# A change to a kernel

A Trainium2 kernel in raw Bass. Each change is traced through the code before it is run; then its result is given, and at the end why.

## The inputs

From the reference program:

~~~python
D_MODEL = 1024
BATCH = 1
SEQ = 1024
DEPTH = 1
HEAD_DIM = 64
MIX_WIDTH = D_MODEL
RWKV_WIDTH = 3 * D_MODEL // 8
LRU_WIDTH = D_MODEL // 4
SBA_WIDTH = MIX_WIDTH - RWKV_WIDTH - LRU_WIDTH
RWKV_HEADS = RWKV_WIDTH // HEAD_DIM
LRU_BLOCKS = LRU_WIDTH // HEAD_DIM
SBA_HEADS = SBA_WIDTH // HEAD_DIM
DECAY_RANK = 64
ICLR_RANK = 64
GATE_RANK = 128
RWKV_GN_EPS = 64e-5
CONV_WIDTH = 4
LRU_C = 8.0
SBA_BLOCK = 128
RWKV_COLS = 3 * RWKV_WIDTH + DECAY_RANK + ICLR_RANK + GATE_RANK
LRU_COLS = 2 * LRU_WIDTH
SBA_COLS = 3 * SBA_WIDTH
IN_COLS = RWKV_COLS + LRU_COLS + SBA_COLS
N_EXPERTS = 16
N_GROUPS = 4
EXPERTS_PER_GROUP = N_EXPERTS // N_GROUPS
TOP_K = 2
D_EXPERT = 512
MOE_BLOCK = 256
ALPHA = (2.0 * DEPTH) ** 0.25
BETA = (8.0 * DEPTH) ** -0.25
LN_EPS = 1e-5
RMS_EPS = 1e-6
kernel_name = 'hymba_rwkv7_rglru_stickbreak_grouped_moe'
~~~

The reference program's inputs, by name, type and shape:

~~~text
x: float32 [1, 1024, 1024]
w_in: float32 [1, 1024, 3072]
shift_mu: float32 [1, 1408]
rwkv_w0: float32 [1, 384]
rwkv_w_up: float32 [1, 64, 384]
rwkv_a0: float32 [1, 384]
rwkv_a_up: float32 [1, 64, 384]
rwkv_g_up: float32 [1, 128, 384]
rwkv_k_k: float32 [1, 384]
rwkv_k_a: float32 [1, 384]
rwkv_r_k: float32 [1, 384]
rwkv_ln_g: float32 [1, 384]
rwkv_ln_b: float32 [1, 384]
lru_conv_w: float32 [1, 4, 256]
lru_conv_b: float32 [1, 256]
lru_wa: float32 [1, 4, 64, 64]
lru_ba: float32 [1, 256]
lru_wx: float32 [1, 4, 64, 64]
lru_bx: float32 [1, 256]
lru_lambda: float32 [1, 256]
lru_norm_g: float32 [1, 256]
sba_norm_g: float32 [1, 384]
w_out: float32 [1, 1024, 1024]
ln1_g: float32 [1, 1024]
ln1_b: float32 [1, 1024]
ln2_g: float32 [1, 1024]
ln2_b: float32 [1, 1024]
router_w: float32 [1024, 16]
router_b: float32 [16]
exp_w_gate: float32 [1, 16, 1024, 512]
exp_w_up: float32 [1, 16, 1024, 512]
exp_w_down: float32 [1, 16, 512, 1024]
~~~

## The kernel

This version passes the check below. Parts that the changes do not touch are left out, as marked.

~~~python
import math
from contextlib import ExitStack
import concourse.bass as bass
from concourse import mybir
F32 = mybir.dt.float32
BF16 = mybir.dt.bfloat16
I32 = mybir.dt.int32
U32 = mybir.dt.uint32
U8 = mybir.dt.uint8
ALU = mybir.AluOpType
ACT = mybir.ActivationFunctionType
AX = mybir.AxisListType
D = 1024
S = 1024
P = 128
NT = S // P
KT = D // P
RW_W, LRU_W, SBA_W = 384, 256, 384
HD = 64
C = 64
NPAIR = RW_W // P
RW_T, LRU_T, SBA_T = 11, 4, 6
# ... lines 23 to 26 left out
HB = 512
E_N, E_G, G_E, E_F = 16, 4, 4, 512
# ... lines 29 to 33 left out
ROWS = S + P
NPE = E_N // 2
MAXR = 2 * S // C + NPE
def wait(e, sem, v):
    if v > 0:
        e.wait_ge(sem, v)
def layer_kernel(nc, t, out):
    ctx = ExitStack()
    with ctx:
        def sb(name, shape, dt=F32):
            return ctx.enter_context(nc.sbuf_tensor(name, shape, dt))
        def sem(name):
            return ctx.enter_context(nc.semaphore(name))
        ident = sb("ident", [P, P])
# ... lines 48 to 54 left out
        restart = sb("restart", [P, S], BF16)
# ... lines 56 to 60 left out
        pc = sb("pc", [P, NPAIR, S // C])
        carry = sb("carry", [P, 2])
        RK = sb("RK", [P, RW_T + 6, S])
        RW = RK[:, 0:RW_T, :]
        KB = RK[:, RW_T:RW_T + 6, :]
        YT = sb("YT", [P, KT, S])
        SQ = sb("SQ", [P, 9, S])
        XS = sb("XS", [P, 12, S])
        TT = sb("TT", [P, 3, S])
        SV = SQ[:, 6:9, :].rearrange("p a b -> p (a b)").rearrange("p (n c) -> p n c", c=SBA_W)
# ... lines 71 to 85 left out
        PS = [ctx.enter_context(nc.psum_tensor(f"PS{i}", [P, 2 * HB], F32)) for i in range(4)]
# ... lines 87 to 91 left out
        s_x = [sem(f"x_or_sums_loaded{i}") for i in range(NT)]
# ... lines 93 to 119 left out
        s_acc, s_put, s_gc = sem("sums_initialized"), sem("scatter_tokens_picked"), sem("block_gate_picked")
        s_hot, s_idp, s_idx, s_x1d = [sem(x) for x in ("dispatch_one_hots", "tokens_in_psum", "block_tokens", "x1_stored")]
        s_pick = sem("block_tokens_picked")
        s_third = [sem(f"weight_thirds_loaded{k}") for k in range(5)]
        s_xg, s_xgp, s_ta, s_td = sem("block_rows"), sem("block_transposed"), sem("xgT_act"), sem("xgT_dve")
        s_g1, s_u1, s_si, s_hd = sem("gate_in_psum"), sem("up_in_psum"), sem("silu_done"), sem("hidden_done")
        s_htp, s_htd, s_y1 = sem("hidden_transposed"), sem("hiddenT_copied"), sem("down_in_psum")
        s_hd2, s_htp2, s_hta = sem("hidden_done_2"), sem("hidden_transposed_2"), sem("hiddenT_copied_2_act")
        s_ya, s_yd, s_ys = sem("y_act"), sem("y_dve"), sem("y_stored")
        s_tick = [sem("sp_passed_wait"), sem("pool_passed_wait")]
# ... lines 130 to 135 stand in the diff
        s_bd, s_ba, s_bt, s_bo = sem("attn_dve"), sem("attn_act"), sem("attnT_copied"), sem("attn_out_copied")
        s_ns = sem("head_squares_act")
        s_na, s_np, s_nd = sem("head_norm_act"), sem("head_norm_pe"), sem("head_norm_dve")
        s_fm, s_fg, s_fq = [sem(f"rwkv_norm_{x}_in_psum") for x in ("means", "gates", "squares")]
        s_f1d, s_f2d, s_f3d, s_f4d = [sem(f"rwkv_norm_{x}") for x in ("centered", "scaled", "biased", "gated")]
        s_fa, s_fb, s_wo2 = sem("rwkv_norm_squared"), sem("rwkv_norm_root"), sem("w_out_late_loaded")
# ... lines 142 to 145 left out
        def proj_sp(e):
            for ct in range(CT):
                if ct >= 4:
                    wait(e, s_pp, ct - 3)
                e.dma_start(XS[:, 8 + ct % 4, :], t["w_in"][ct]).then_inc(s_w[ct % 4], 16)
                if ct < 2:
                    for kt in range(0, 1) if ct == 0 else range(1, KT):
                        e.dma_start(XS[:, kt, :], t["xT"][kt]).then_inc(s_x[kt], 16)
            for k in range(1, 4):
                wait(e, s_pp, CT - 4 + k)
                e.dma_start(XS[:, 8 + k, :], t["w_v"][:, (k - 1) * S:k * S]).then_inc(s_w[k], 16)
        FIRST_PAIR, PAIRS, WHOLE = 2, 6, 2
        XSUM = [SQ[:, 2 * i:2 * i + 2, :].rearrange("p a b -> p (a b)").rearrange("p (k c) -> p k c", k=4) for i in range(4)]
        XQ = {(j, k): XS[:, 4 * j:4 * j + 4, k * HB:(k + 1) * HB] for j in range(2) for k in range(2)}
        WSUM = YT[:, 0:3, :].rearrange("p a b -> p (a b)").rearrange("p (s i c) -> p s i c", s=2, i=3)
        def weights_of(p):
            n = FIRST_PAIR + 2 * p
            a, b = [XS[:, 8 + (n + i) % 4, :] for i in range(2)]
            s1, s2, s4 = [WSUM[:, p % 2, i, :] for i in range(3)]
            return n, a[:, 0:HB], a[:, HB:S], b[:, 0:HB], b[:, HB:S], s1, s2, s4
        def pair_rows(p):
            n = FIRST_PAIR + 2 * p
            return (YT[:, 3 + n, :], YT[:, 4 + n, :]) if n < LRU_T else (YT[:, 7, :], TT[:, 2, :])
        def x_sums(e):
            for kt in range(KT):
                wait(e, s_x[kt], 16)
            e.tensor_tensor(XSUM[0], XQ[0, 1], XQ[0, 0], ALU.subtract).then_inc(s_ts, 1)
            wait(e, s_ts, 1)
            e.tensor_tensor(XSUM[1], XQ[1, 1], XSUM[0], ALU.subtract).then_inc(s_ts, 1)
            e.tensor_tensor(XSUM[2], XQ[1, 1], XQ[0, 1], ALU.subtract).then_inc(s_ts, 1)
            wait(e, s_ts, 2)
            e.tensor_tensor(XSUM[3], XQ[1, 0], XSUM[1], ALU.subtract).then_inc(s_ts, 1)
        def weight_sums(e, p):
# ... lines 179 to 185 left out
            e.tensor_tensor(s2, s1, a1, ALU.subtract).then_inc(s_ss, 1)
            wait(e, s_ss, 4 * p + 2)
            e.tensor_tensor(b1, a1, b1, ALU.subtract).then_inc(s_ss, 1)
            e.tensor_tensor(s4, a2, s2, ALU.subtract).then_inc(s_ss, 1)
# ... lines 190 to 220 left out
        def pair_act(e, p, after):
# ... lines 222 to 225 left out
            e.copy(A[:, 0:HB], quarter(p, 0)).then_inc(s_me, 1)
            after(n)
            after(n + 1)
            if r >= 0:
                wait(e, s_derived, 1)
                wait(e, s_md, 7 * (p + 1))
                for i, x in enumerate((A, B)):
                    e.activation(RW[:, r + i, :], x, ACT.Identity, scale=v1(V_NMU + r + i)).then_inc(s_pa, 1)
        def pair_dve(e, p, after):
# ... lines 235 to 242 left out
            add(A[:, HB:S], 1, A[:, 0:HB])
# ... lines 244 to 248 left out
            add(B[:, 0:HB], 3, A[:, HB:S])
            wait(e, s_mp, 5 * p + 5)
            wait(e, s_md, d0 + 3)
            add(B[:, HB:S], 4, B[:, 0:HB])
            add(A[:, HB:S], 4, A[:, HB:S])
# ... lines 254 to 258 left out
            add(A[:, HB:S], 6, A[:, HB:S])
            if r >= 0:
                for i, x in enumerate((A, B)):
                    wait(e, s_pa, r + i + 1)
                    e.scalar_tensor_tensor(RW[:, r + i, 1:S], x[:, 0:S - 1], v1(V_MU + r + i), RW[:, r + i, 1:S],
# ... lines 264 to 277 left out
        def first_pe(e):
            for kt in range(KT):
                wait(e, s_x[kt], 16)
                for n in range(2):
                    if kt == 0:
                        wait(e, s_w[n], 16)
                    for half in range(2):
                        m = e.matmul(PS[n][:, half * HB:(half + 1) * HB], XS[:, 8 + n, kt * P:(kt + 1) * P],
                                     XS[:, kt, half * HB:(half + 1) * HB], start=kt == 0, stop=kt == KT - 1)
                    if kt == KT - 1:
                        m.then_inc(s_pp, 1)
        def proj_pe(e, n):
            proj_free(e, n)
            acc = PS[n % 2]
            if n < CT:
                wait(e, s_w[n % 4], 16 * (n // 4 + 1))
                for half in range(2):
                    if half and paired(n - 2):
                        wait(e, s_md, 7 * PAIRS)
                    for kt in range(KT):
                        m = e.matmul(acc[:, half * HB:(half + 1) * HB], XS[:, 8 + n % 4, kt * P:(kt + 1) * P],
                                     XS[:, kt, half * HB:(half + 1) * HB], start=kt == 0, stop=kt == KT - 1)
# ... lines 300 to 309 left out
        def proj_act(e, n):
            wait(e, s_pp, n + 1)
            if n < LRU_T:
                e.copy(YT[:, 3 + n, :], PS[n % 2][:, :]).then_inc(s_pe, 1)
            elif n < RW_END:
                r = n - LRU_T
                wait(e, s_derived, 1)
                e.activation(RW[:, r, :], PS[n % 2][:, :], ACT.Identity, scale=v1(V_NMU + r)).then_inc(s_pa, 1)
            elif n < RW_END + NPAIR:
                e.mul(SQ[:, n - RW_END, :], PS[n % 2][:, :], HD ** -0.5).then_inc(s_pe, 1)
            elif n < CT:
                e.copy(SQ[:, n - RW_END, :], PS[n % 2][:, :]).then_inc(s_pe, 1)
            else:
                e.copy(SV[:, n - CT, :], PS[n % 2][:, 0:SBA_W]).then_inc(s_pe, 1)
# ... lines 324 to 328 left out
        def exp_ln(e):
            e.preload_act_table_set("natural_log_exp_and_others")
# ... lines 331 to 335 left out
            def step(ins):
                ins.then_inc(s_ld[u], 1)
                n[0] += 1
                return n[0]
# ... lines 340 to 379 left out
        def lru_act(e, u, part):
            A, B, Cc, Dd, G, X = lru_bufs(u)
            if part == 0:
# ... lines 383 to 388 left out
                e.activation(B, B, ACT.Tanh, scale=0.7978845608028654).then_inc(s_la, 1)
# ... lines 390 to 398 left out
                e.activation(B, Cc, ACT.Tanh, scale=v1(V_C + u)).then_inc(s_la, 1)
                return
            if part == 2:
                wait(e, s_lp, u * LP + 3)
                wait(e, s_la, u * LA + 10)
                e.activation(B, PS[2][:, :], ACT.Ln, scale=1.0 / HD, bias=consts[:, 0:1]).then_inc(s_la, 1)
                wait(e, s_la, u * LA + 11)
                e.activation(B, B, ACT.Exp, scale=-0.5).then_inc(s_la, 1)
# ... lines 407 to 409 left out
            e.activation(Cc, Cc, ACT.Exp, scale=v1(V_NC + u)).then_inc(s_la, 1)
# ... lines 411 to 414 left out
            e.activation(X, B, ACT.Ln, scale=2.0).then_inc(s_la, 1)
            wait(e, s_ld[u], 10)
            wait(e, s_la, u * LA + 8)
            e.activation(A, A, ACT.Exp, scale=0.5).then_inc(s_la, 1)
# ... lines 419 to 451 left out
        def rw_act(e, g, part):
            T1, T2, T3, K, B, Y, r, k, v = rw_bufs(g)
            a0, d0, p0 = g * RA + 1, g * RD, g * RP
            if part == 0:
# ... lines 456 to 467 left out
                e.activation(Y, k, ACT.Square, scale=v1(V_KK + g)).then_inc(s_ra, 1)
                return
            if part == 2:
                wait(e, s_rd, d0 + 7)
                wait(e, s_ra, a0 + 6)
                e.activation(T3, T2, ACT.Exp, scale=-DECAY).then_inc(s_ra, 1)
                wait(e, s_ra, a0 + 7)
                e.activation(T2, T2, ACT.Exp, scale=DECAY).then_inc(s_ra, 1)
# ... lines 476 to 479 left out
            e.activation(Y, Y, ACT.Ln, scale=2.0 ** 16).then_inc(s_ra, 1)
            wait(e, s_ra, a0 + 4)
            e.activation(Y, Y, ACT.Exp, scale=-0.5, bias=consts[:, 1:2]).then_inc(s_ra, 1)
            wait(e, s_rd, d0 + 3)
            wait(e, s_ra, a0 + 5)
            e.activation(T1, T1, ACT.Exp, scale=-DECAY).then_inc(s_ra, 1)
# ... lines 486 to 489 left out
            def step(ins):
                ins.then_inc(s_rd, 1)
                n[0] += 1
# ... lines 493 to 554 left out
        def masks_pool(e):
# ... lines 556 to 564 left out
            for dst, src in const_loads:
                e.dma_start(dst, src).then_inc(s_const, 16)
# ... lines 567 to 569 left out
            def step(ins):
                ins.then_inc(s_own, 1)
                n[0] += 1
                e.wait_ge(s_own, n[0])
# ... lines 574 to 608 left out
        def lam_act(e):
# ... lines 610 to 613 left out
            e.activation(a, a, ACT.Exp, scale=-1.0).then_inc(s_lamc, 1)
# ... lines 615 to 647 left out
        def mats_pool(e):
# ... lines 649 to 655 left out
            for b in range(NB):
# ... lines 657 to 671 left out
                e.tensor_copy(KS[DIAG[1], 1, :], KB[DIAG[1], 1, tk]).then_inc(s_mo, 1)
# ... lines 673 to 823 left out
        def mats_act(e, b):
            yield
            def rows(g, bank):
                wait(e, s_pk, 3 * b + g + 1)
                e.copy(BUF[:, g, KK:KKC + 1, :], RB(bank).rearrange("p (k c) -> p k c", k=4)).then_inc(s_tok, 1)
            def level(lv):
                wait(e, s_pm, b * NM1 + lv)
                e.copy(blocks(M1), spread(PS[2 + lv % 2])).then_inc(s_m1, 1)
# ... lines 832 to 849 left out
            e.copy(JG[:, :, :], PS[3][:, :].rearrange("p (c x) -> p c x", c=2)[:, :, 0:2 * GC]).then_inc(s_wy, 1)
            yield
            wait(e, s_pj, b + 1)
            e.copy(JG[:, :, :], PS[3][:, :].rearrange("p (c x) -> p c x", c=2)[:, :, 0:2 * GC]).then_inc(s_jg, 1)
# ... lines 854 to 938 left out
        def rnorm_root(e, j):
            g, t, O, Y, x, bank, squares = item(j)
            wait(e, s_fq, j + 1)
            e.activation(x, squares, ACT.Ln, scale=1.0 / HD, bias=consts[:, 2:3]).then_inc(s_fb, 1)
            wait(e, s_fb, 2 * j + 1)
            e.activation(x, x, ACT.Exp, scale=-0.5).then_inc(s_fb, 1)
# ... lines 945 to 967 left out
        two = lambda x: x.rearrange("p (h c) -> p h c", h=2)
# ... lines 969 to 972 left out
        heads = [(hh, slice(hh * HD, (hh + 1) * HD)) for hh in range(2)]
        def sba_pe(e, j):
# ... lines 975 to 980 left out
            if step == 3:
# ... lines 982 to 984 left out
                for hh, h in heads:
                    ins = e.matmul(Z[:, hh, 0:w], SQ[h, g, i * P:(i + 1) * P], SQ[h, 3 + g, lo:hi],
# ... lines 987 to 989 left out
            if step in (0, 2):
# ... lines 991 to 993 left out
                for k in range(len(tiles)):
                    ins = e.transpose(PS[1][:, k * P:(k + 1) * P], E2[u % 2][:, hh, k * P:(k + 1) * P], ident[:, :])
# ... lines 996 to 1010 left out
        def sba_turned(e, u, hh):
            if 0 <= u < NU:
# ... lines 1013 to 1015 left out
                e.copy(AT2[u % 2][:, hh, 0:w], PS[1][:, 0:w]).then_inc(s_bt, 1)
        def sba_act(e, j):
# ... lines 1018 to 1025 left out
            if step == 2 and last:
                wait(e, s_bv, u + 1)
                e.copy(YT[:, 5 + g, i * P:(i + 1) * P], PS[1][:, HB + (i % 4) * P:HB + (i % 4 + 1) * P])\
                 .then_inc(s_bo, 1)
            if step == 3:
# ... lines 1031 to 1034 left out
                e.activation(E2[u % 2][:, :, 0:w], Z[:, :, 0:w], ACT.Sigmoid, scale=-1.0).then_inc(s_ba, 1)
# ... lines 1036 to 1055 left out
        def sba_weights(e, u):
# ... lines 1057 to 1060 left out
            if not last:
                e.tensor_tensor(two(carry[:, :]), R[:, :, 0:1], keep[:, :, 0:1], ALU.mult).then_inc(s_bc, 1)
                wait(e, s_bc, carried[u] + 1)
                if w == P:
                    e.tensor_scalar_max(carry[:, :], carry[:, :], ident[:, 0:1]).then_inc(s_bc, 1)
# ... lines 1066 to 1077 left out
        SN = [(TT[:, 2, :], PS[0]), (TT[:, 1, :], PS[0]), (TT[:, 2, :], PS[1])]
        def snorm_square(e, g):
# ... lines 1080 to 1084 left out
            e.activation(SN[g][0], YT[:, 5 + g, :], ACT.Square).then_inc(s_ns, 1)
        def snorm_root(e, g):
            x, sums = SN[g]
            wait(e, s_np, g + 1)
            e.activation(x, sums[:, :], ACT.Ln, scale=1.0 / HD, bias=consts[:, 0:1]).then_inc(s_na, 1)
            wait(e, s_na, 2 * g + 1)
            e.activation(x, x, ACT.Exp, scale=-0.5).then_inc(s_na, 1)
        def snorm_pe(e, g):
            x, sums = SN[g]
# ... lines 1094 to 1096 left out
            heads_sum(e, sums, x).then_inc(s_np, 1)
        def beside_act(e, k):
            if k == 2:
                exp_ln(e)
# ... lines 1101 to 1118 left out
        def snorm_dve(e, g):
            wait(e, s_na, 2 * g + 2)
            e.scalar_tensor_tensor(YT[:, 5 + g, :], YT[:, 5 + g, :], v1(V_SG + g), SN[g][0], ALU.mult, ALU.mult)\
                .then_inc(s_nd, 1)
        WO = [SQ[:, i, :] for i in (5, 6, 7, 0, 3, 1, 4, 2)]
        XR = [KB[:, i, :] for i in (3, 4, 5, 0, 1, 2)]
        LN1 = [SQ[:, 8, :], TT[:, 2, :]]
        LN2 = [XS[:, 0, :], XS[:, 1, :]]
        X1 = RW[:, 0:NT, :]
        X1T = TT[:, 0, :]
        RX = RW[:, 8:11, :].rearrange("p a b -> p (a b)")
        roff = [0]
        def small(n):
            a = roff[0]
            roff[0] += n
            return RX[:, a:a + n]
        ones, onesb, beforeb = small(P), small(P // 2).bitcast(BF16), small(P // 2).bitcast(BF16)
# ... lines 1136 to 1142 stand in the diff
        NCOL = MAXR + 1
        col_iota, row_iota = small(NCOL).bitcast(I32), small(P).bitcast(I32)
        tile_no, row_one, row_trash = small(2 * NT), small(1), small(1)
        block_tok = small(NCOL).bitcast(U32)
# ... lines 1147 to 1152 stand in the diff
        NORM_D, NORM_A = 6, 3
        def over(x, n):
            return x.rearrange("p (m o) -> p m o", o=1).broadcast_to([P, x.shape[1], n])
        def under(x, n):
            return x.rearrange("p (o m) -> p o m", o=1).broadcast_to([P, n, x.shape[1]])
        def out_residual(e, i):
            d0 = NORM_D * i
            x, st, m = XR[i % 6], stats[:, i % 2, :], mv[:, i, :]
# ... lines 1161 to 1171 left out
        def out_shift(e, i):
            m = mv[:, i, :]
# ... lines 1174 to 1189 left out
        def out_root_act(e, i):
            m, d0, a0 = mv[:, i, :], NORM_D * i, NORM_A * i
# ... lines 1192 to 1194 left out
            e.activation(m[:, 2:3], m[:, 2:3], ACT.Exp, scale=-0.5).then_inc(s_n1a, 1)
        def out_norm_act(e, i):
            m, d0, a0 = mv[:, i, :], NORM_D * i, NORM_A * i
            wait(e, s_n1d, d0 + 4)
            wait(e, s_n1a, a0 + 2)
            e.activation(X1[:, i, :], XR[i % 6], ACT.Identity, scale=m[:, 2:3], bias=m[:, 3:4]).then_inc(s_n1a, 1)
        def store_x1(e, i):
            wait(e, s_n1d, NORM_D * (i + 1))
            e.dma_start(x1d[i * P:(i + 1) * P, :], X1[:, i, :]).then_inc(s_x1d, 16)
            if i == 0:
                e.dma_start(x1d[S:ROWS, :], X1[:, i, :]).then_inc(s_x1d, 16)
        def mixed_sp(e):
            for k, kts in enumerate(((3, 4), (5, 6))):
# ... lines 1208 to 1236 left out
        def out_pe(e, i, halves=range(2), kts=OUT_KT):
            for half in halves:
                for kt in kts:
# ... lines 1240 to 1254 left out
                    ins = e.matmul(PS[i % 2][:, half * HB:(half + 1) * HB], YT[:, kt, i * P:(i + 1) * P],
# ... lines 1256 to 1391 left out
        def logits_act(e, i):
            wait(e, s_x1p, i + 1)
            wait(e, s_lg, i)
            e.copy(X1T, PS[2][:, :]).then_inc(s_x1t, 1)
# ... lines 1396 to 1405 left out
        def router_consts_pe(e):
# ... lines 1407 to 1410 left out
            e.matmul(PS[3][:, HB - 2 * E_N:HB], ones, rt_sums, start=True, stop=True).then_inc(s_csp, 1)
# ... lines 1412 to 1415 left out
        def logits_dve(e, i):
            m, l = mv[:, i, :], lg[:, i * E_N:(i + 1) * E_N]
# ... lines 1418 to 1424 left out
        lg, pr, pm, pos = [small(NT * E_N) for _ in range(4)]
        am = small(NT * E_N // 2).bitcast(BF16)
        hi, lo = [small(2 * NT * E_G) for _ in range(2)]
        cand, rank4, either = [small(NT * G_E) for _ in range(3)]
        oh4, top = small(2 * NT * G_E), small(2 * NT * G_E)
        oh12, k16_2 = small(2 * NT * E_N), small(2 * NT * E_N)
        oh1, oh2, k16 = oh12[:, 0:NT * E_N], oh12[:, NT * E_N:], k16_2[:, 0:NT * E_N]
        q1, q2, q3, g4 = [small(NT * E_G) for _ in range(4)]
        c8 = [small(NT) for _ in range(3)]
        halves, key, in_order, zero, row_at, row_of = [small(E_N) for _ in range(6)]
        rounds, r_end, r_sta = [small(NPE) for _ in range(3)]
        ahead_of, holds, weighed = [YT[:, 1, P * k:P * (k + 1)] for k in range(3)]
        pos_i, pos_h = [YT[:, 1, P * k:P * (k + 1)].bitcast(I32) for k in (3, 4)]
        n_int = small(E_N).bitcast(I32)
        place, place_f, empty = small(2 * NT), small(NCOL), small(NCOL)
        place_i, place_b, place_r = [small(2 * NT).bitcast(I32) for _ in range(3)]
        row_hot = YT[:, 3, :].bitcast(BF16)
        col_hot = YT[:, 4, 0:2 * NT * NCOL].bitcast(BF16).rearrange("p (k v c) -> p k v c", v=2, c=NCOL)
        in_col = YT[:, 4, 2 * NT * NCOL:3 * NT * NCOL].bitcast(BF16).rearrange("p (k c) -> p k c", c=NCOL)
        gate_hot = YT[:, 2, 0:3 * NT * NCOL].bitcast(BF16).rearrange("p (k v c) -> p k v c", v=3, c=NCOL)
        gate_bf = YT[:, 2, 3 * NT * NCOL:3 * NT * NCOL + 3 * NT].bitcast(BF16).rearrange("p (v k) -> p v k", v=3)
        assert roff[0] <= 3 * S
        def te(x):
            return x.rearrange("p (i e) -> p i e", e=E_N)
        def router_pool(e):
            wait(e, s_f4d, len(ITEMS))
            e.memset(ones, 1.0)
# ... lines 1452 to 1459 left out
            e.iota(half_row, [[C, 2], [0, NPE]], base=0, channel_multiplier=0, allow_small_or_imprecise_dtypes=True)
            for n in range(NPE):
                r = NPE - 1 if n == 0 else (n - 1) // 2 if n % 2 else NPE - 1 - n // 2
                e.memset(rank_at[:, n:n + 1], float(r))
                e.memset(rank_at[:, NPE + n:NPE + n + 1], float(r + 1 if n else 0))
# ... lines 1465 to 1468 left out
            e.iota(row_trash, [[0, 1]], base=S + 1, channel_multiplier=1, allow_small_or_imprecise_dtypes=True)\
# ... lines 1470 to 1475 left out
        def router_dve(e):
            n = [0]
            def step(ins):
                ins.then_inc(s_q, 1)
                n[0] += 1
                e.wait_ge(s_q, n[0])
# ... lines 1482 to 1485 left out
            TTo(te(lg), te(lg), over(c8[0], E_N), ALU.subtract).then_inc(s_qd, 1)
# ... lines 1487 to 1490 left out
            def go(ins):
                ins.then_inc(s_q, 1)
                n[0] += 1
            go(TTo(duo(hi), quad(pr)[:, :, 0::2], quad(pr)[:, :, 1::2], ALU.max))
            step(TTo(duo(lo), quad(pr)[:, :, 0::2], quad(pr)[:, :, 1::2], ALU.min))
            go(TTo(over(q1, 1), duo(hi)[:, :, 0:1], duo(hi)[:, :, 1:2], ALU.max))
            go(TTo(over(q2, 1), duo(hi)[:, :, 0:1], duo(hi)[:, :, 1:2], ALU.min))
# ... lines 1498 to 1501 left out
            step(TTo(quad(g4), quad(q1), over(c8[0], E_G), ALU.is_equal))
            step(TTo(quad(g4), quad(g4), under(rev4, NT), ALU.mult))
            step(RED(c8[1], quad(g4), AX.X, ALU.max))
            step(TTo(quad(g4), quad(g4), over(c8[1], E_G), ALU.is_equal))
# ... lines 1506 to 1508 left out
            cols = lambda x: x.rearrange("p (i o b) -> p i o b", o=1, b=G_E).broadcast_to([P, NT, G_E, G_E])
            step(TTo(quad(pm), quad(pr), over(g4, G_E), ALU.mult))
            step(RED(quad(cand), turned(pm), AX.X, ALU.add))
            step(TTo(square(k16), rows(cand), cols(cand), ALU.is_ge))
            step(TTo(te(k16), te(k16), under(earlier, NT), ALU.mult))
            step(TTo(square(pm), square(k16), turned(k16), ALU.subtract))
# ... lines 1515 to 1517 left out
            step(TTo(both4(oh4), twice4(rank4),
                     rank_of.rearrange("p (k o b) -> p k o b", k=2, o=1).broadcast_to([P, 2, NT, G_E]), ALU.is_equal))
            step(TTo(either, oh4[:, 0:NT * G_E], oh4[:, NT * G_E:], ALU.add))
            wait(e, s_q, n[0])
            TTo(square(am), rows(g4), cols(either), ALU.mult).then_inc(s_qd, 1)
            for k, oh in enumerate((oh1, oh2)):
                go(TTo(square(oh), rows(g4), cols(oh4[:, k * NT * G_E:(k + 1) * NT * G_E]), ALU.mult))
# ... lines 1525 to 1533 left out
            step(e.tensor_scalar_add(n_int, count, float(C - 1)))
            step(e.tensor_single_scalar(n_int, n_int, 6, ALU.logical_shift_right))
            step(e.tensor_scalar_max(halves, n_int, 1.0))
            step(e.scalar_tensor_tensor(key[:, 1:], halves[:, 1:], float(E_N), rev16[:, 1:], ALU.mult, ALU.add))
            sides = lambda x: x.rearrange("p (s a b) -> p s a b", s=2, b=NPE)
            along = lambda x: x.rearrange("p (s o b) -> p s o b", s=2, o=1).broadcast_to([P, 2, NPE, NPE])
            across = lambda x: x.rearrange("p (s a o) -> p s a o", s=2, o=1).broadcast_to([P, 2, NPE, NPE])
            step(TTo(sides(ahead_of), along(key), across(key), ALU.is_gt))
            step(RED(rank.rearrange("p (s a) -> p s a", s=2), sides(ahead_of), AX.X, ALU.add))
            step(TTo(sides(holds), along(rank), across(rank_at), ALU.is_equal))
            step(TTo(sides(weighed), sides(holds), along(halves), ALU.mult))
            step(RED(in_order.rearrange("p (s a) -> p s a", s=2), sides(weighed), AX.X, ALU.add))
            step(TTo(rounds, in_order[:, 0:NPE], in_order[:, NPE:E_N], ALU.max))
            step(e.tensor_tensor_scan(r_end, rounds, zero[:, 0:NPE], 0.0, ALU.add, ALU.add))
            step(TTo(r_sta, r_end, rounds, ALU.subtract))
            step(e.scalar_tensor_tensor(row_at.rearrange("p (s a) -> p s a", s=2), under(r_sta, 2), float(P),
                                        half_row.rearrange("p (s a) -> p s a", s=2), ALU.mult, ALU.add))
            step(TTo(sides(weighed), holds.rearrange("p (s a b) -> p s b a", s=2, b=NPE), along(row_at), ALU.mult))
# ... lines 1552 to 1555 left out
            step(e.scalar_tensor_tensor(pos, pos_h, float(C), pos_i, ALU.mult, ALU.add))
# ... lines 1557 to 1564 left out
            step(e.tensor_single_scalar(place_r, place_i, P - 1, ALU.bitwise_and))
            rh = row_hot.rearrange("p (k c) -> p k c", c=P)
            step(TTo(in_col, under(col_iota, 2 * NT), over(place_b, NCOL), ALU.is_equal))
            e.tensor_scalar_mul(col_hot[:, :, 0, :], in_col, row_one)
            step(TTo(col_hot[:, :, 1, :], in_col, over(tile_no, NCOL), ALU.mult))
            for k in range(2):
# ... lines 1571 to 1577 stand in the diff
            both_gates = gate.rearrange("p k i -> p (k i)")
            step(e.tensor_copy(gate_bf[:, 0, :], both_gates))
            step(TTo(gate_rest, both_gates, gate_bf[:, 0, :], ALU.subtract))
            step(e.tensor_copy(gate_bf[:, 1, :], gate_rest))
            step(TTo(gate_rest, gate_rest, gate_bf[:, 1, :], ALU.subtract))
            step(e.tensor_copy(gate_bf[:, 2, :], gate_rest))
            wait(e, s_idp, 1)
            step(e.tensor_copy(place_f, PS[2][:, 256:256 + NCOL]))
            step(e.tensor_scalar(empty, place_f, 0.0, row_trash, ALU.is_equal, ALU.mult))
            step(e.scalar_tensor_tensor(place_f, PS[2][:, 256 + NCOL:256 + 2 * NCOL], float(P), place_f, ALU.mult,
                                        ALU.add))
            e.scalar_tensor_tensor(block_tok, place_f, -1.0, empty, ALU.add, ALU.add).then_inc(s_idx, 1)
# ... lines 1590 to 1593 left out
            step(e.tensor_copy(block_gate, PS[2][:, HB:HB + NCOL]))
            step(TTo(block_gate, block_gate, PS[2][:, HB + NCOL:HB + 2 * NCOL], ALU.add))
            TTo(block_gate, block_gate, PS[2][:, HB + 2 * NCOL:HB + 3 * NCOL], ALU.add).then_inc(s_gates, 1)
# ... lines 1597 to 1621 left out
            ins.then_inc(s_gp, 1)
        x1d = nc.dram_tensor("x1d", (ROWS, D), F32).ap()
        sums = nc.dram_tensor("sums", (ROWS, D), F32).ap()
        flat = lambda x: x.rearrange("p a b -> p (a b)")
        THIRDS = [[[flat(XS[:, 0:4, :])], [flat(SQ[:, 0:4, :])]],
                  [[flat(XS[:, 4:8, :])], [flat(SQ[:, 4:8, :])]],
# ... lines 1628 to 1634 stand in the diff
            j = n % 3
            w, width = t[("w_gate", "w_upx", "w_down")[j]], (E_F, E_F, D)[j]
            src = (w[x] if isinstance(x, int) else w[bass.ds(x, 1)].rearrange("o a b -> (o a) b"))
            src = src.rearrange("(a p) f -> p a f", p=P)
            at = 0
            for piece in THIRDS[n % 5][k]:
                rows = piece.shape[1] // width
                e.dma_start(piece.rearrange("p (a f) -> p a f", f=width), src[:, at:at + rows, :])\
# ... lines 1643 to 1651 left out
        def table(e, at, hi, lo=0):
            return e.value_load(tab[0:1, at:at + 1], min_val=lo, max_val=hi)
        def all_rounds(e):
            return e.Fori(0, table(e, NPE, MAXR, NPE))
        def ahead(e, *sems):
            for x in sems:
                e.sem_inc(x)
        def moe_sp(e):
            for i in range(4, NT):
                store_x1(e, i)
            for i in range(NT):
                wait(e, s_scaled, i + 1)
                e.dma_start(sums[i * P:(i + 1) * P, :], X1[:, i, :]).then_inc(s_acc, 16)
            wait(e, s_tab, 1)
            for n in range(3 * NPE):
                pair = n // 3
                if n == 3:
                    wait(e, s_acc, 16 * NT)
                    wait(e, s_ys, 16)
                if n >= 5:
                    before_it = n - 5
                    r = table(e, before_it // 3 + 1, MAXR, 1)
                    if before_it % 3 == 2:
                        e.wait_ge(s_y1, r + 1)
                    else:
                        e.wait_ge((s_g1, s_u1)[before_it % 3], r)
                    e.sem_inc(s_tick[0])
                if n == 1:
                    wait(e, s_xg, 16)
                for k in range(2):
                    if pair or k:
                        load_third(e, n, k, table(e, E_N + NPE * k + pair, E_N - 1))
            r = table(e, NPE - 1, MAXR, 1)
            e.wait_ge(s_y1, r + 1)
# ... lines 1686 to 1693 stand in the diff
        def moe_pool(e):
            e.wait_ge(s_scaled, 1)
            e.dma_start(sums[S:ROWS, :], X1[:, 0, :]).then_inc(s_ys, 16)
            e.wait_ge(s_idx, 1)
            e.wait_ge(s_x1d, 16 * (NT + 1))
            e.tensor_copy(cur_tok, block_tok[:, 0:1]).then_inc(s_pick, 1)
            e.wait_ge(s_pick, 1)
            e.indirect_dma_start(Xg, None, x1d, bass.IndirectOffsetOnAxis(cur_tok, 0)).then_inc(s_xg, 16)
# ... lines 1702 to 1708 stand in the diff
                e.sem_inc(s_tick[1])
                e.indirect_dma_start(Xg, None, x1d, bass.IndirectOffsetOnAxis(cur_tok, 0)).then_inc(s_xg, 16)
                e.wait_ge(s_ys, i * 16)
                e.tensor_copy(put_tok, block_tok[:, bass.ds(i - 1, 1)]).then_inc(s_put, 1)
                e.wait_ge(s_put, i)
                e.wait_ge(s_ya, i + 1)
                e.wait_ge(s_yd, i + 1)
# ... lines 1716 to 1721 stand in the diff
            if half == 1:
                ins.then_inc(s_xgp, 1)
        def two_experts(e, acc, rows, n, at, start, stop):
            for k, r in enumerate(DIAG):
                ins = e.matmul(acc[r, :], rows[:, r], third_cols(n, k, at, HB), start=start, stop=stop)
            return ins
        def moe_pe(e):
            ahead(e, s_xgp, s_htp, s_htp2, s_y1)
            keep_clock(e, PS[0][:, 0:HB], 16)
            e.wait_ge(s_xg, 16)
# ... lines 1732 to 1734 left out
            def body(i, pair):
                n = 3 * pair
# ... lines 1737 to 1739 left out
                e.wait_ge(s_hd2, i + 1)
                for kt in range(KT):
                    ins = two_experts(e, PS[0][:, 0:HB], XgT[:, kt * P:(kt + 1) * P], n, kt * E_F, kt == 0, kt == KT - 1)
                ins.then_inc(s_g1, 1)
# ... lines 1744 to 1747 left out
                ins.then_inc(s_u1, 1)
                e.wait_ge(s_xg, 16 * (i + 2))
                xg_transposes(e, 0)
                e.wait_ge(s_hd, i + 2)
                e.wait_ge(s_htd, i + 1)
                for f in range(2):
                    ins = e.transpose(PS[2][:, f * P:(f + 1) * P], Hh[:, f * P:(f + 1) * P], ident[:, :])
                ins.then_inc(s_htp, 1)
                e.wait_ge(s_hd2, i + 2)
                e.wait_ge(s_hta, i + 1)
                for f in range(2, FT):
                    ins = e.transpose(PS[2][:, f * P + HB - 2 * P:(f + 1) * P + HB - 2 * P], Hh[:, f * P:(f + 1) * P],
                                      ident[:, :])
                ins.then_inc(s_htp2, 1)
                xg_transposes(e, 1)
                e.wait_ge(s_third[(n + 2) % 5], third_loaded(n + 2))
                e.wait_ge(s_ya, i + 1)
                e.wait_ge(s_yd, i + 1)
                e.wait_ge(s_htd, i + 2)
                for half in range(2):
                    for f in range(FT):
                        if half == 0 and f == 2:
                            e.wait_ge(s_hta, i + 2)
                        ins = two_experts(e, PS[3][:, half * HB:(half + 1) * HB], HhT[:, f * P:(f + 1) * P], n + 2,
# ... lines 1772 to 1779 stand in the diff
            e.wait_ge(s_xgp, 2)
            e.copy(XgT[:, 0:HB], PS[1][:, 0:HB]).then_inc(s_ta, 1)
            def body(i):
                e.wait_ge(s_g1, i + 1)
                e.wait_ge(s_hd2, i + 1)
                e.activation(Sg, PS[0][:, 0:HB], ACT.Silu).then_inc(s_si, 1)
                e.wait_ge(s_htp2, i + 2)
                e.wait_ge(s_y1, i + 1)
                e.copy(HhT[:, 2 * P:4 * P], PS[2][:, HB:HB + 2 * P]).then_inc(s_hta, 1)
                e.wait_ge(s_xgp, i + 3)
                e.copy(XgT[:, 0:HB], PS[1][:, 0:HB]).then_inc(s_ta, 1)
                e.wait_ge(s_y1, i + 2)
# ... lines 1792 to 1804 stand in the diff
                e.wait_ge(s_htp2, i + 1)
                for f, done in ((0, s_hd), (2, s_hd2)):
                    e.tensor_tensor(Hh[:, f * P:(f + 2) * P], Sg[:, f * P:(f + 2) * P],
                                    PS[0][:, HB + f * P:HB + (f + 2) * P], ALU.mult).then_inc(done, 1)
                e.wait_ge(s_htp, i + 2)
                e.wait_ge(s_y1, i + 1)
                e.tensor_copy(HhT[:, 0:2 * P], PS[2][:, 0:2 * P]).then_inc(s_htd, 1)
                e.wait_ge(s_xgp, i + 3)
                e.tensor_copy(XgT[:, HB:2 * HB], PS[1][:, HB:2 * HB]).then_inc(s_td, 1)
                e.wait_ge(s_ya, i + 1)
                e.wait_ge(s_yd, i + 1)
                e.tensor_copy(cur_gate, block_gate[:, bass.ds(i, 1)]).then_inc(s_gc, 1)
                e.wait_ge(s_gc, i + 1)
# ... lines 1818 to 1827 stand in the diff
            for half in range(2):
                ins = e.bn_stats(st[:, 6 * half:6 * half + 6], x[:, half * HB:(half + 1) * HB])
            ins.then_inc(s_f1, 1)
            wait(e, s_f1, 2 * i + 1)
# ... lines 1832 to 1838 stand in the diff
            e.mul(m[:, 0:1], m[:, 3:4], 1.0 / D).then_inc(s_f2, 1)
            wait(e, s_f2, 3 * n + 2)
            e.activation(spare, x, ACT.Square, scale=-1.0, bias=m[:, 0:1], accum_out=m[:, 1:2]).then_inc(s_f2, 1)
        def final_root(e, i):
            m = mv[:, i, :]
            if i < BY_DVE:
                wait(e, s_f1, 2 * (i + 1))
            else:
                wait(e, s_f2, 3 * (i - BY_DVE + 1))
            e.activation(m[:, 2:3], m[:, 1:2], ACT.Ln, scale=1.0 if i < BY_DVE else 1.0 / D, bias=consts[:, 3:4])\
# ... lines 1849 to 1877 stand in the diff
            mixed_sp(e)
            moe_sp(e)
            final_sp(e)
        @block.gpsimd
        def _(e):
            masks_pool(e)
# ... lines 1884 to 1894 left out
        for g, n in enumerate(RW_AT):
# ... lines 1896 to 1900 left out
        def _(e):
# ... lines 1902 to 1907 left out
                    pair_act(e, pair_at(n), after)
                elif not paired(n):
                    proj_act(e, n)
                    after(n)
            for b in range(NB):
                side_by_side(mats_act, sba_act, beside_act, e, b)
# ... lines 1914 to 1921 stand in the diff
            x_sums(e)
            lru = [lru_dve(e, u) for u in range(2)]
            def after(n):
                for u in LRU_DVE_AFTER.get(n, ()):
                    next(lru[u], None)
# ... lines 1927 to 1929 left out
                proj_dve(e, r)
            for g in range(NPAIR):
                rw_dve(e, g)
            for b in range(NB):
                side_by_side(mats_dve, sba_dve, beside_dve, e, b, LEAD)
# ... lines 1935 to 1941 stand in the diff
                for f, *args in PE_AFTER.get(n, ()):
                    f(e, *args)
            first_pe(e)
            for n in range(FIRST_PAIR, CT + NT):
                if pair_at(n) is not None:
# ... lines 1947 to 1955 left out
def lay_out(inputs, np):
# ... lines 1957 to 1963 left out
    order = [*range(RW_T, RW_END), *range(RW_T), *range(RW_END, CT)]
    a = {
        "x": f["x"][0],
        "xT": f["x"][0].T.reshape(KT, P, S),
# ... lines 1968 to 1982 left out
def kernel(**inputs):
# ... lines 1984 to 1990 left out
    out = nc.dram_tensor("out", (1, S, D), F32, kind="ExternalOutput").ap()
# ... lines 1992 to 1994 left out
~~~

## The check

Each version is built for the chip and then run in the instruction-level simulator with its race detector on. The run must end, and the outputs must be finite and agree with the reference within bounds. A version can fail by a data race, a semaphore race, a deadlock, NaN or inf, wrong values, a read of memory that it has not written, or a refusal by the build. The simulator fills memory that was never written with NaN and refuses most reads of bytes that still belong to an earlier tile.

## Change 1, to the kernel above

~~~diff
--- before.py
+++ after.py
@@ -130,6 +130,7 @@
         s_l2, s_n2a, s_out, s_scaled = sem("norm2_consts"), sem("norm2_act"), sem("out_stored"), sem("x1_scaled")
         s_f1, s_f2, s_f3, s_f4 = [sem(f"norm2_{x}") for x in ("moments_dve", "moments_act", "times_gain", "plus_bias")]
         s_init = sem("identities_set")
+        s_same, s_samep, s_ug = sem("last_tokens_dve"), sem("last_tokens_pe"), sem("last_rows_moved")
         s_tl, s_ul = sem("inverse_level"), sem("inverse_transposed_level")
         s_bz, s_bx, s_bv = sem("z_in_psum"), sem("attn_transposed"), sem("attn_v_in_psum")
         s_bc = sem("attn_carry_kept")
@@ -1136,7 +1137,7 @@
         rt_w = small(KT * E_N)
         rt_b = small(E_N)
         rt_bias, rt_sums, rt_const = small(KT * E_N), small(2 * E_N), small(2 * E_N)
-        stats, mv = small(2 * 12).rearrange("p (b c) -> p b c", b=2), small(NT * 4).rearrange("p (b c) -> p b c", b=NT)
+        stats, mv = small(2 * 12).rearrange("p (b c) -> p b c", b=2), small((NT + 2) * 4).rearrange("p (b c) -> p b c", b=NT + 2)
         gate = small(2 * NT).rearrange("p (k i) -> p k i", k=2)
         gate_rest = small(2 * NT)
         tab = small(64).bitcast(I32)
@@ -1147,6 +1148,8 @@
         block_gate = small(NCOL)
         cur_tok, put_tok = small(1).bitcast(U32), small(1).bitcast(U32)
         cur_gate = small(1)
+        last_tok, last_at = small(2), small(2)
+        last_rows = small(2).bitcast(U32)
         rev4, rev16 = small(G_E), small(E_N)
         earlier, rank_of = small(G_E * G_E), small(2 * G_E)
         rank, rank_at, e_iota, half_row = [small(E_N) for _ in range(4)]
@@ -1571,7 +1574,8 @@
                 TTo(rh[:, k * NT:(k + 1) * NT, :], under(row_iota, NT), over(place_r[:, k * NT:(k + 1) * NT], P),
                     ALU.is_equal).then_inc(s_hot, 1)
             step(e.tensor_copy(tab[:, 0:NPE], r_sta))
-            step(e.tensor_copy(tab[:, NPE:NPE + 1], r_end[:, NPE - 1:NPE]))
+            go(e.tensor_copy(tab[:, NPE:NPE + 1], r_end[:, NPE - 1:NPE]))
+            go(e.tensor_scalar_add(tab[:, NPE + 1:NPE + 2], r_end[:, NPE - 1:NPE], -2.0))
             step(TTo(sides(weighed), sides(holds), along(e_iota), ALU.mult))
             step(RED(in_order.rearrange("p (s a) -> p s a", s=2), sides(weighed), AX.X, ALU.add))
             e.tensor_copy(tab[:, E_N:2 * E_N], in_order).then_inc(s_tab, 1)
@@ -1628,7 +1632,13 @@
                   [[flat(XS[:, 8:12, :])], [flat(KB[:, 0:4, :])]],
                   [[flat(RW[:, 0:4, :])], [flat(RW[:, 4:8, :])]],
                   [[flat(KB[:, 4:6, :]), flat(TT[:, 0:2, :])], [flat(YT[:, 5:8, :]), SQ[:, 8, :]]]]
-        FIN = [XS[:, 2, :], XS[:, 3, :], *[SQ[:, i, :] for i in range(4)], KB[:, 4, :], KB[:, 5, :]]
+        FIN = [XS[:, 2, :], XS[:, 3, :], *[SQ[:, i, :] for i in range(4)], KB[:, 4, :], KB[:, 5, :],
+               YT[:, 6, :], YT[:, 7, :]]
+        LAST_Y = YT[:, 5, :]
+        LAST_SUMS = [PS[0], PS[1]]
+        last_diag = YT[:, 3, HB:HB + 2 * P]
+        rows_across = PS[2][:, HB - 2 * P:HB]
+        same = [SQ[:, 8, 2 * P * k:2 * P * (k + 1)] for k in range(2)]
         Xg, XgT, Yb = YT[:, 0, :], YT[:, 1, :], YT[:, 4, :]
         Sg, Hh, HhT = YT[:, 2, 0:HB], YT[:, 2, HB:2 * HB], YT[:, 3, 0:HB]
         def load_third(e, n, k, x):
@@ -1686,8 +1696,8 @@
             e.sem_inc(s_tick[0])
             for k in range(2):
                 e.dma_start(LN2[k], t["ln"][2 + k:3 + k, :].broadcast_to([P, D])).then_inc(s_l2, 16)
-            total = table(e, NPE, MAXR, NPE)
-            e.wait_ge(s_ys, total * 16 + 16)
+            added = table(e, NPE + 1, MAXR, NPE - 2)
+            e.wait_ge(s_ys, added * 16 + 16)
             e.sem_inc(s_tick[0])
             for i in range(NT):
                 e.dma_start(FIN[i], sums[i * P:(i + 1) * P, :]).then_inc(s_x[i], 16)
@@ -1702,7 +1712,7 @@
             wait(e, s_tab, 1)
             total = table(e, NPE, MAXR, NPE)
             e.wait_ge(s_acc, 16 * NT)
-            with e.Fori(1, total + 1) as i:
+            with e.Fori(1, total - 1) as i:
                 e.wait_ge(s_xgp, i + 1)
                 e.tensor_copy(cur_tok, block_tok[:, bass.ds(i, 1)]).then_inc(s_pick, 1)
                 e.wait_ge(s_pick, i + 1)
@@ -1716,6 +1726,25 @@
                 e.sem_inc(s_tick[1])
                 e.indirect_dma_start(sums, bass.IndirectOffsetOnAxis(put_tok, 0), Yb, None, compute_op=ALU.add)\
                  .then_inc(s_ys, 16)
+            for i in (total - 1, total):
+                e.wait_ge(s_xgp, i + 1)
+                e.tensor_copy(cur_tok, block_tok[:, bass.ds(i, 1)]).then_inc(s_pick, 1)
+                e.wait_ge(s_pick, i + 1)
+                e.sem_inc(s_tick[1])
+                e.indirect_dma_start(Xg, None, x1d, bass.IndirectOffsetOnAxis(cur_tok, 0)).then_inc(s_xg, 16)
+            e.wait_ge(s_same, 3)
+            e.wait_ge(s_l2, 32)
+            added = table(e, NPE + 1, MAXR, NPE - 2)
+            e.wait_ge(s_ys, added * 16 + 16)
+            e.sem_inc(s_tick[1])
+            for k in range(2):
+                e.indirect_dma_start(FIN[NT + k], None, sums, bass.IndirectOffsetOnAxis(last_rows[:, k:k + 1], 0))\
+                 .then_inc(s_ug, 16)
+            e.wait_ge(s_out, 16 * NT)
+            for k in range(2):
+                e.wait_ge(s_f4, NT + k + 1)
+                e.indirect_dma_start(out[0], bass.IndirectOffsetOnAxis(last_rows[:, k:k + 1], 0), FIN[NT + k], None)\
+                 .then_inc(s_ug, 16)
         def xg_transposes(e, half):
             for kt in range(half * KT // 2, (half + 1) * KT // 2):
                 ins = e.transpose(PS[1][:, kt * P:(kt + 1) * P], Xg[:, kt * P:(kt + 1) * P], ident[:, :])
@@ -1772,8 +1801,27 @@
                                           f * D + half * HB, f == 0, f == FT - 1)
                 ins.then_inc(s_y1, 1)
             for pair in range(NPE):
+                if pair == NPE - 1:
+                    e.wait_ge(s_same, 4)
+                    e.matmul(rows_across, ones, last_diag, start=True, stop=True).then_inc(s_samep, 1)
                 with e.Fori(table(e, pair, MAXR), table(e, pair + 1, MAXR, 1)) as i:
                     body(i, pair)
+            def last_sums(acc, k, src, half, y):
+                return e.matmul(acc[:, half * HB:(half + 1) * HB], same[src][:, k * P:(k + 1) * P],
+                                y[:, half * HB:(half + 1) * HB], start=src == 0, stop=src == 1)
+            total = table(e, NPE, MAXR, NPE)
+            e.wait_ge(s_same, 6)
+            for half in range(2):
+                last_sums(LAST_SUMS[0], 0, 0, half, Yb)
+            e.wait_ge(s_ya, total + 1)
+            e.wait_ge(s_yd, total + 1)
+            for half in range(2):
+                ins = last_sums(LAST_SUMS[0], 0, 1, half, LAST_Y)
+            ins.then_inc(s_samep, 1)
+            for half in range(2):
+                for src, y in enumerate((Yb, LAST_Y)):
+                    ins = last_sums(LAST_SUMS[1], 1, src, half, y)
+            ins.then_inc(s_samep, 1)
         def moe_act(e):
             ahead(e, s_ya, s_hta)
             wait(e, s_tab, 1)
@@ -1792,13 +1840,44 @@
                 e.wait_ge(s_ys, i * 16 + 16)
                 e.wait_ge(s_gc, i + 1)
                 e.activation(Yb[:, 0:HB], PS[3][:, 0:HB], ACT.Copy, scale=cur_gate).then_inc(s_ya, 1)
-            with all_rounds(e) as i:
+            total = table(e, NPE, MAXR, NPE)
+            with e.Fori(0, total - 1) as i:
                 body(i)
+            for i in range(BY_DVE, BY_DVE + 2):
+                final_moments_act(e, i)
+            e.wait_ge(s_g1, total)
+            e.wait_ge(s_hd2, total)
+            e.activation(Sg, PS[0][:, 0:HB], ACT.Silu).then_inc(s_si, 1)
+            exp_ln(e)
+            for i in range(BY_DVE + 2):
+                final_root(e, i)
+            final_moments_act(e, BY_DVE + 2)
+            e.wait_ge(s_htp2, total + 1)
+            e.wait_ge(s_y1, total)
+            e.copy(HhT[:, 2 * P:4 * P], PS[2][:, HB:HB + 2 * P]).then_inc(s_hta, 1)
+            final_root(e, BY_DVE + 2)
+            for i in range(BY_DVE + 3, NT):
+                final_moments_act(e, i)
+                final_root(e, i)
+            e.wait_ge(s_y1, total + 1)
+            e.wait_ge(s_gc, total)
+            e.activation(LAST_Y[:, 0:HB], PS[3][:, 0:HB], ACT.Copy, scale=cur_gate).then_inc(s_ya, 1)
+            for i in range(NT, NT + 2):
+                final_moments_act(e, i)
+                final_root(e, i)
         def moe_dve(e):
             ahead(e, s_hd, s_hd2, s_yd, s_htd)
             wait(e, s_gates, 1)
             e.wait_ge(s_xgp, 2)
             e.tensor_copy(XgT[:, HB:2 * HB], PS[1][:, HB:2 * HB]).then_inc(s_td, 1)
+            total = table(e, NPE, MAXR, NPE)
+            e.tensor_copy(last_tok, block_tok[:, bass.ds(total - 2, 2)]).then_inc(s_same, 1)
+            e.wait_ge(s_same, 1)
+            e.scalar_tensor_tensor(last_at, last_tok, float(S), last_tok, ALU.is_lt, ALU.mult).then_inc(s_same, 1)
+            e.wait_ge(s_same, 2)
+            e.tensor_copy(last_rows, last_at).then_inc(s_same, 1)
+            e.tensor_scalar_mul(last_diag[:, 0:P], ident[:, :], last_at[:, 0:1])
+            e.tensor_scalar_mul(last_diag[:, P:2 * P], ident[:, :], last_at[:, 1:2]).then_inc(s_same, 1)
             def body(i):
                 e.wait_ge(s_u1, i + 1)
                 e.wait_ge(s_si, i + 1)
@@ -1818,10 +1897,59 @@
                 e.wait_ge(s_y1, i + 2)
                 e.wait_ge(s_ys, i * 16 + 16)
                 e.tensor_scalar_mul(Yb[:, HB:2 * HB], PS[3][:, HB:2 * HB], cur_gate).then_inc(s_yd, 1)
-            with all_rounds(e) as i:
+            with e.Fori(0, total - 1) as i:
                 body(i)
+            wait(e, s_l2, 32)
+            wait(e, s_samep, 1)
+            for k in range(2):
+                e.tensor_scalar(same[k], rows_across, last_tok[:, k:k + 1], None, ALU.is_equal).then_inc(s_same, 1)
+            for i in range(BY_DVE):
+                final_moments_dve(e, i)
+            for i in range(BY_DVE):
+                final_gain(e, i)
+            for i in range(BY_DVE):
+                final_bias(e, i)
+            e.wait_ge(s_u1, total)
+            e.wait_ge(s_si, total)
+            e.wait_ge(s_htp2, total)
+            for f, done in ((0, s_hd), (2, s_hd2)):
+                e.tensor_tensor(Hh[:, f * P:(f + 2) * P], Sg[:, f * P:(f + 2) * P],
+                                PS[0][:, HB + f * P:HB + (f + 2) * P], ALU.mult).then_inc(done, 1)
+            e.wait_ge(s_htp, total + 1)
+            e.wait_ge(s_y1, total)
+            e.tensor_copy(HhT[:, 0:2 * P], PS[2][:, 0:2 * P]).then_inc(s_htd, 1)
+            e.wait_ge(s_ya, total)
+            e.wait_ge(s_yd, total)
+            e.tensor_copy(cur_gate, block_gate[:, bass.ds(total - 1, 1)]).then_inc(s_gc, 1)
+            for i in range(BY_DVE, BY_DVE + 2):
+                final_gain(e, i)
+                final_bias(e, i)
+            final_gain(e, BY_DVE + 2)
+            e.wait_ge(s_gc, total)
+            e.wait_ge(s_y1, total + 1)
+            e.tensor_scalar_mul(LAST_Y[:, HB:2 * HB], PS[3][:, HB:2 * HB], cur_gate).then_inc(s_yd, 1)
+            final_bias(e, BY_DVE + 2)
+            for k in range(2):
+                final_gain(e, NT - 2 + k)
+                final_bias(e, NT - 2 + k)
+                last_rows_dve(e, k)
+            for i in range(NT, NT + 2):
+                final_gain(e, i)
+                final_bias(e, i)
         BY_DVE = 3
-        spare = SQ[:, 4, :]
+        spare = TT[:, 0, :]
+        def moments_ready(e, i):
+            if i < NT:
+                wait(e, s_x[i], 32)
+            else:
+                wait(e, s_same, 6 + 2 * (i - NT + 1))
+        def last_rows_dve(e, k):
+            x = FIN[NT + k]
+            wait(e, s_samep, 2 + k)
+            wait(e, s_ug, 32)
+            for half in range(2):
+                cols = slice(half * HB, (half + 1) * HB)
+                e.tensor_tensor(x[:, cols], x[:, cols], LAST_SUMS[k][:, cols], ALU.add).then_inc(s_same, 1)
         def final_moments_dve(e, i):
             x, st, m = FIN[i], stats[:, i % 2, :], mv[:, i, :]
             wait(e, s_x[i], 32)
@@ -1832,7 +1960,7 @@
             e.bn_aggr(m[:, 0:2], st).then_inc(s_f1, 1)
         def final_moments_act(e, i):
             x, m, n = FIN[i], mv[:, i, :], i - BY_DVE
-            wait(e, s_x[i], 32)
+            moments_ready(e, i)
             wait(e, s_f2, 3 * n)
             e.activation(spare, x, ACT.Identity, accum_out=m[:, 3:4]).then_inc(s_f2, 1)
             wait(e, s_f2, 3 * n + 1)
@@ -1849,29 +1977,24 @@
              .then_inc(s_n2a, 1)
             wait(e, s_n2a, 2 * i + 1)
             e.activation(m[:, 2:3], m[:, 2:3], ACT.Exp, scale=-0.5).then_inc(s_n2a, 1)
-        def final_apply(e, i):
+        def final_gain(e, i):
+            x, m = FIN[i], mv[:, i, :]
+            if i < BY_DVE:
+                wait(e, s_f1, 2 * (i + 1))
+            else:
+                wait(e, s_f2, 3 * (i - BY_DVE + 1))
+            e.scalar_tensor_tensor(x, x, m[:, 0:1], LN2[0], ALU.subtract, ALU.mult).then_inc(s_f3, 1)
+        def final_bias(e, i):
             x, m = FIN[i], mv[:, i, :]
             wait(e, s_n2a, 2 * (i + 1))
-            e.scalar_tensor_tensor(x, x, m[:, 0:1], LN2[0], ALU.subtract, ALU.mult).then_inc(s_f3, 1)
             wait(e, s_f3, i + 1)
             e.scalar_tensor_tensor(x, x, m[:, 2:3], LN2[1], ALU.mult, ALU.add).then_inc(s_f4, 1)
-        def final_dve(e):
-            e.wait_ge(s_l2, 32)
-            for i in range(BY_DVE):
-                final_moments_dve(e, i)
-            for i in range(NT):
-                final_apply(e, i)
-        def final_act(e):
-            for i in range(BY_DVE):
-                final_root(e, i)
-            for i in range(BY_DVE, NT):
-                final_moments_act(e, i)
-                final_root(e, i)
         def final_sp(e):
             for i in range(NT):
                 wait(e, s_f4, i + 1)
                 e.dma_start(out[0, i * P:(i + 1) * P, :], FIN[i]).then_inc(s_out, 16)
             e.wait_ge(s_out, 16 * NT)
+            e.wait_ge(s_ug, 16 * 4)
         @block.sync
         def _(e):
             proj_sp(e)
@@ -1914,8 +2037,6 @@
             after_delta_act(e)
             router_act(e)
             moe_act(e)
-            exp_ln(e)
-            final_act(e)
         @block.vector
         def _(e):
             masks_dve(e)
@@ -1935,7 +2056,6 @@
             after_delta_dve(e)
             router_dve(e)
             moe_dve(e)
-            final_dve(e)
         @block.tensor
         def _(e):
             def after(n):
~~~

### Trace

1. The hunks in order.
- New semaphores `s_same`, `s_samep`, `s_ug`.
- `mv` grows to `NT + 2` rows of 4; `last_tok`, `last_at`, `last_rows` are carved from RX.
- `router_dve`: the `step` on `tab[NPE]` becomes `go`, and `tab[NPE + 1]` = total − 2 is added.
- `FIN` gains `YT[:, 6]`, `YT[:, 7]`. New aliases: `LAST_Y = YT[:, 5]`, `LAST_SUMS = PS[0], PS[1]`, `last_diag = YT[:, 3, 512:768]`, `rows_across = PS[2][:, 256:512]`, `same` in `SQ[:, 8, 0:512]`.
- `moe_sp` waits `s_ys >= added * 16 + 16` before the FIN loads.
- `moe_pool` loops to total − 2, gathers twice more, gathers and scatters `FIN[8]`, `FIN[9]`.
- `moe_pe` writes `rows_across` before pair 7 and `LAST_SUMS` after the loops.
- `moe_act` and `moe_dve` peel the last round and absorb the final norm; `spare` moves to `TT[:, 0]`.
- `final_apply` splits into `final_gain` and `final_bias`; `final_sp` waits `s_ug >= 64`.

2. `s_ys` counts. T is the total, at least 8. Pool posts 16 for the trash rows, then one scatter per i = 1..T−2, so the final count is 16(T−1) = `added * 16 + 16`. ACT and DVE `body(i)` for i ≤ T−2 wait `i * 16 + 16` ≤ 16(T−1), which is reached. Round T−2 stays in `Yb`, round T−1 goes to `LAST_Y`, and neither is scattered.

3. `tab[NPE + 1]`. Written with `go`; later `step`s wait on the cumulative `s_q`, and `s_tab` follows them. Readers wait `s_tab`. DVE's own `table(e, NPE, ...)` sits behind those `step` waits and `wait(e, s_gates, 1)`.

4. `s_same` counts on DVE: `last_tok` 1, `last_at` 2, `last_rows` 3, second `last_diag` half 4, `same[0]` 5, `same[1]` 6, `last_rows_dve(0)` 7 and 8, `last_rows_dve(1)` 9 and 10. `moments_ready` waits 8 for i = 8 and 10 for i = 9. One in-order engine increments, and the values match.

5. Thirds against the new aliases. Third n uses `THIRDS[n % 5]`, n = 0..23. Pair 7 uses 21, 22, 23, slots 1, 2, 3. Slot 4 (`KB[4:6]`, `TT[0:2]`, `YT[5:8]`, `SQ[8]`) last holds n = 19, the up weights of pair 6; slot 0 last holds n = 20, the down weights of pair 6. Are `same`, `LAST_Y`, `spare`, `FIN[8..9]` written while PE still reads them? `same` waits `s_samep >= 1`, incremented by the matmul PE issues after all of pair 6; the Trainium skill, "PSUM — Partial Sum Buffer", states that matmuls complete in program order. `FIN[8..9]` waits `s_l2 >= 32`, and SP issues those loads after `wait_ge(s_y1, r + 1)` with r the start of pair 7. `spare` follows `s_x[i] >= 32`, behind the same SP wait. `LAST_Y` follows `s_y1 >= T + 1`. All four close.

6. `last_diag` overwrites `YT[:, 3, 512:768]`, part of `row_hot`. DVE writes it after `s_gates` and `s_xgp >= 2`; the transposes behind `s_xgp` come after PE's dispatch matmuls. `HhT` occupies only columns 0:512. No overlap.

7. `rows_across` lies in the first bank of PS[2], columns 256:512. The same bank, columns 0:256, takes the `s_htp` transposes and DVE's `e.tensor_copy(HhT[:, 0:2 * P], PS[2][:, 0:2 * P])`. The PSUM page warns that disjoint columns of one bank still collide. PE's write: in the preceding `body(i)` the down matmuls waited `s_htd >= i + 2`, so that DVE read is done. DVE's next read waits `s_htp >= i + 2`, after the write. DVE's `same` reads come after `body(T−2)`; PE's transposes of round T−1 wait `s_hd >= T + 1`, which DVE increments later in its stream. ACT uses `PS[2][:, HB:]`, the other bank. Transposes with start clear bits, not data, so the 256 columns survive. The earlier token data at `PS[2][:, 256:...]` was read by DVE before `s_idx`.

8. FIN loads moved two rounds earlier. They now need only `s_ys >= 16(T−1)` and the end of pair 6. `FIN[0..5]` are in slot 0, `FIN[6..7]` in slot 4, `LN2` in slot 0; all are free after pair 6. The last scatter into `sums` is counted by the same wait. `FIN[2..5]` no longer share with `spare`.

9. Stale rows. Tokens of rounds T−2 and T−1 get incomplete rows in `out` first; Pool waits `s_out >= 128` and overwrites them. Empty slots have `last_tok` = S + p, `last_at` = 0. `same[src][p, kP + q]` = (`last_at[q, k]` == `last_tok[p, src]`), so empty sources never match, and an empty destination computes the full row of token 0, a correct value. Column T of `block_tok` exists, NCOL = 41.

10. Two scatters into `out[0]`:
```
for k in range(2):
    e.wait_ge(s_f4, NT + k + 1)
    e.indirect_dma_start(out[0], ...(last_rows[:, k:k + 1], 0), FIN[NT + k], None).then_inc(s_ug, 16)
```
Scatter 1 waits only `s_f4 >= 10`, not `s_ug >= 48`. Do their rows overlap? Every empty slot maps to row 0, and blocks of 64 per expert half are rarely full in the last rounds, so row 0 very likely appears in both, as does any token routed to both rounds. The Trainium skill, "DMA: Bandwidth & Descriptors", states that two DMAs on the same queue are not ordered and that indices must be unique within one scatter. `s_f4 >= 10` depends on `s_ug >= 32` only, which the two gathers meet. Nothing chains scatter 0's completion to scatter 1. The bytes written are equal in value, but the two writes to `out` are unordered: a write-write race in DRAM.

11. `s_ug` waits. 32 is met by both gathers alone, since the scatters wait `s_f4 >= 9`, which follows that wait. 64 needs all four. No ambiguity.

12. `LAST_SUMS`. PE writes PS[0] after `s_same >= 6` and `body(T−1)`. `Yb` of round T−2 is complete, since `body(T−1)` waited `s_ya`, `s_yd >= T`. PS[0] readers: Silu precedes `Hh`, and PE waited `s_hd2 >= T + 1`. PS[1]: `body(T−1)` still transposes into it with nobody copying; the earlier copies were covered by the waits of that body's gate matmuls, partly in lines 1737 to 1739, which are left out. Each half is its own bank with start on src 0.

13. Deadlock test. DVE blocks on `s_x[0..2] >= 32` before round T−1's `Hh`. The loads need scatter T−2, which needs `s_ya`, `s_yd >= T − 1`, already met. `final_bias(0)` needs ACT's `final_root`, after moments 3, 4 and `s_g1 >= T`, which PE gives after `s_hd2 >= T`. SP's weight loads wait only on rounds up to pair 6. If pair 7 has one round, DVE's `s_samep` wait follows PE's `body(T−2)`, which DVE has fed. Pool's peeled gathers wait `s_xgp >= T + 1`, posted in `body(T−2)`. No cycle.

14. `final_gain` waits the moments, `final_bias` waits root and `s_f3`; gains and biases issue in order 0..9, so counts match. `final_root(5)` follows moments 5 with `s_f2 >= 9`.

15. Weighing. Counts, banks and aliases close. The open fault is step 10: two unordered scatters to overlapping rows of `out`, on every schedule if row 0 or a shared token appears in both. The forecast is a data race in DRAM at the second scatter.

Verdict before the run: it fails with a data race (chance of passing: 42 in 100).

### Result

The version failed with a data race.

~~~text
RaceCondition: Single-core race (core 0)
WRITE(out) without proper synchronization with prior op WRITE(out) that updates last_rows_moved to 48, but this WRITE only waited on last_rows_moved >= 32. Both are SDMA packets (numbered per (queue, engine) ring, over the whole run, in the order their producers registered them): prior is packets on SWDGE queue 0 (qPoolDynamic) engines 5,6,7 (#48 on engine 0); current is packets on SWDGE queue 0 (qPoolDynamic) engines 0,1,2,3,4,5,6,7,8,9,10,11,12,13,14,15 (#49 on engine 0): the two DMAs spray these bytes over their engines differently (or the simulator does not know which engine moves which by [cut]
Prior Instruction I-1466 :  PL DMACopy out=[dt.float32@out_set:[[1024, 1024], [1, 1024]]] in=[dt.float32@YT_set+6144:[[8192, 128], [1, 1024]], dt.uint32@RK_set+9220:[[17408, 128], [1, 1]], R[Pool_last_index_1464]] queue=qPoolDynamic mode=Copy oob_is_err=True cce_op=AluOpType.bypass single_packet=False ant_dge_precooked=False  update:S[last_rows_moved]+=16
Current Instruction I-1470 :  PL DMACopy out=[dt.float32@out_set:[[1024, 1024], [1, 1024]]] in=[dt.float32@YT_set+7168:[[8192, 128], [1, 1024]], dt.uint32@RK_set+9221:[[17408, 128], [1, 1]], R[Pool_last_index_1468]] queue=qPoolDynamic mode=Copy oob_is_err=True cce_op=AluOpType.bypass single_packet=False ant_dge_precooked=False  update:S[last_rows_moved]+=16
~~~

## Trying a fix

Step 10 found this fault: I-1466 is the scatter of `FIN[NT]` from `YT_set+6144`, raising `last_rows_moved` to 48, and I-1470 is that of `FIN[NT + 1]` from `YT_set+7168`. The latter must wait `s_ug >= 48`; 32 proves only the gathers. The engine list is cut.

~~~diff
--- before.py
+++ after.py
@@ -1744,4 +1744,5 @@
             for k in range(2):
                 e.wait_ge(s_f4, NT + k + 1)
+                e.wait_ge(s_ug, 32 + 16 * k)
                 e.indirect_dma_start(out[0], bass.IndirectOffsetOnAxis(last_rows[:, k:k + 1], 0), FIN[NT + k], None)\
                  .then_inc(s_ug, 16)
~~~

The two gathers and scatter 0 sum to exactly 48, so the new wait proves that scatter 0 has landed before scatter 1 starts. No other increment can fill it, and scatter 0 needs nothing from scatter 1, so no deadlock arises; `final_sp` still reaches 64. Empty slots repeat row 0 inside one scatter, but with equal values. The remaining risk is the final comparison, which the race stopped short of. Chance of passing: 88 in 100.

The patched version passed the check.

The pass confirms that the wait closes the reported race and that the outputs agree with the reference in the simulator; the patched version was not run on a chip. The patch orders the two writes and so cures the fault, giving up the overlap of the scatters. A round with two or more empty slots still names row 0 more than once in one scatter, against the rule that step 10 cites; by the code those writes carry equal bytes. "The engine list is cut" is false: both engine lists are printed in full.

## Why change 1 failed

The Trainium skill, "DMA: Bandwidth & Descriptors", gives the rule: one queue does not order a DMA's write after an earlier DMA's write, and only the full completion count shows that the data has landed. Before the change no two writes met, since in the printed code only `final_sp` wrote `out`, in disjoint row tiles. By the code, a row in both scatters gets equal bytes, so either order leaves the same values: the race shows in the check, and the printed run shows no wrong output.

The trace in hindsight. Step 10 decided it, with the right cause and counts. Step 8 is false in "`FIN[2..5]` no longer share with `spare`": they are `SQ[:, 0..3]` and the old `spare` was `SQ[:, 4, :]`, so they never shared. The old `spare` lay in slot 1, which holds pair 7's gate weights (n = 21). Steps 6 and 12 rested partly on left-out PE lines; the patched version differs by one wait and passes, so the simulator raises nothing there. Step 10 guessed that row 0 overlaps; the message confirms a conflict but not the row.

To carry over. When two DMAs may write the same bytes, such as two indirect scatters whose indices can share a row, check that the later one is ordered after the earlier one; a wait before it is issued, direct or through another engine, for the earlier one's full completion count does this. Padding slots that map to a common row are one way to share it. Queue order and equal values do not order the writes.
